# A change to a kernel

A Trainium2 kernel in raw Bass. Each change is traced through the code before it is run; then its result is given, and at the end why.

## The inputs

From the reference program:

~~~python
D_MODEL = 2048
BATCH = 1
SEQ = 256
DEPTH = 2
CHUNK = 64
N_MIXERS = 2
N_ATTN_LAYERS = (DEPTH + 1) // 2
N_CONV_LAYERS = DEPTH // 2
HEAD_DIM = 64
N_Q_HEADS = D_MODEL // HEAD_DIM
N_KV_HEADS = 8
GROUPS = N_Q_HEADS // N_KV_HEADS
WINDOW = 128
WINDOW_CHUNKS = WINDOW // CHUNK
ROPE_THETA = 500000.0
ROT_DIM = HEAD_DIM // 4
ROT_HALF = ROT_DIM // 2
CONV_WIDTH = 31
D_FF = 5632
FFN_CONV_WIDTH = 3
LN_EPS = 1e-5
ALPHA = (2.0 * DEPTH) ** 0.25
BETA = (8.0 * DEPTH) ** -0.25
kernel_name = "hybrid_swa_sink_conformer_convffn_deepnorm"
_drawn_inputs = setup_inputs
def setup_inputs(seed: int = 0) -> dict:
    key = jax.random.key(seed)
    ks = jax.random.split(key, 20)
    f32 = jnp.float32
    d, hd = D_MODEL, N_Q_HEADS * HEAD_DIM
    kvd = N_KV_HEADS * HEAD_DIM
    def nrm(k, shape, scale):
        return jax.random.normal(k, shape, f32) * scale
    return {
        "x": jax.random.normal(ks[0], (BATCH, SEQ, d), f32),
        "attn_wq": nrm(ks[1], (N_ATTN_LAYERS, d, hd), d ** -0.5),
        "attn_wk": nrm(ks[2], (N_ATTN_LAYERS, d, kvd), d ** -0.5),
        "attn_wv": nrm(ks[3], (N_ATTN_LAYERS, d, kvd), d ** -0.5 * BETA),
        "attn_wo": nrm(ks[4], (N_ATTN_LAYERS, hd, d), hd ** -0.5 * BETA),
        "attn_sinks": nrm(ks[5], (N_ATTN_LAYERS, N_Q_HEADS), 0.5),
        "conv_w_in": nrm(ks[6], (N_CONV_LAYERS, d, 2 * d), d ** -0.5),
        "conv_dw": nrm(ks[7], (N_CONV_LAYERS, CONV_WIDTH, d), CONV_WIDTH ** -0.5),
        "conv_norm_g": 1.0 + nrm(ks[8], (N_CONV_LAYERS, d), 0.02),
        "conv_norm_b": nrm(ks[9], (N_CONV_LAYERS, d), 0.02),
        "conv_w_out": nrm(ks[10], (N_CONV_LAYERS, d, d), d ** -0.5 * BETA),
        "ffn_w_up": nrm(ks[11], (DEPTH, d, 2 * D_FF), d ** -0.5),
        "ffn_dw": nrm(ks[12], (DEPTH, FFN_CONV_WIDTH, 2 * D_FF), FFN_CONV_WIDTH ** -0.5),
        "ffn_w_down": nrm(ks[13], (DEPTH, D_FF, d), D_FF ** -0.5 * BETA),
        "norm_g": 1.0 + nrm(ks[14], (DEPTH, 2, d), 0.02),
        "norm_b": nrm(ks[15], (DEPTH, 2, d), 0.02),
    }
def setup_inputs(seed=0):
    import zlib
    import numpy as np
    out = dict(_drawn_inputs(seed))
    spreads = {}
    factors = {'attn_sinks': 199.414,
     'conv_norm_g': 69.848,
     'conv_norm_b': 67.961,
     'attn_wq': 3.494,
     'attn_wk': 3.481,
     'attn_wv': 2.712,
     'attn_wo': 2.69}
    for name, (base, spread) in spreads.items():
        noise = np.random.default_rng([zlib.crc32(name.encode()), seed]).standard_normal(out[name].shape)
        drawn = base * np.exp(spread * noise) if base else spread * noise
        out[name] = __import__('jax').numpy.asarray(drawn.astype(out[name].dtype))
    for name, factor in factors.items():
        out[name] = (out[name] * factor).astype(out[name].dtype)
    return out
~~~

## The kernel

This version passes the check below. Parts that the changes do not touch are left out, as marked.

~~~python
from contextlib import ExitStack
import numpy as np
import concourse.bass as bass
from concourse import mybir
ACT = mybir.ActivationFunctionType
ALU = mybir.AluOpType
AX = mybir.AxisListType
F32 = mybir.dt.float32
F32R = mybir.dt.float32r
P = 128
T = 256
TT = T // P
D = 2048
KD = D // P
F = 5632
KF = F // P
# ... lines 17 to 21 left out
CHUNK = 64
# ... lines 23 to 26 left out
DEPTH = 2
EPS = 1e-5
ALPHA = (2.0 * DEPTH) ** 0.25
SCALE = HD ** -0.5
BANK = 512
SBUF_START = 16512
RING = 4
CE = 1024
HALF = D // 2
AB = 4
BEGUN_TAPS = 2
ACT_TAPS = [4] * (D // P - 2) + [6, 6]
PE_TAPS = [0] * (D // P - 2) + [5, 12]
# ... lines 40 to 48 stand in the diff
for _name, _elements in (("wk", D * KVD), ("wv", D * KVD), ("wq", D * D), ("wo", D * D), ("up0", D * 2 * F),
                         ("down0", F * D), ("w_in", D * 2 * D), ("w_out", D * D), ("up1", D * 2 * F),
                         ("down1", F * D)):
    TURN[_name] = _t
    _t += _elements // (P * CE * RING)
TURNS = _t
def broadcast_rows(vector, n=P):
    return bass.AP(tensor=vector.tensor, offset=vector.offset, ap=[[0, n]] + [list(d) for d in vector.ap[1:]])
def trunk(nc, x_in, wq, wk, wv, wo, sinks, w_in, conv_dw, conv_g, conv_b, w_out, w_up, ffn_dw, w_down,
          norm_g, norm_b, rope, out):
    with ExitStack() as ctx:
        def sem(name):
            return ctx.enter_context(nc.semaphore(name))
# ... lines 62 to 73 left out
        XT_AT = place[0]
        xT = put("xT", [P, KD, 2 * T], F32R)
        HT_AT = place[0]
# ... lines 77 to 94 left out
        TURNED_AT = place[0]
# ... lines 96 to 102 left out
        rows = at("rows", [P, 2, D], F32, XT_AT)
# ... lines 104 to 128 left out
        forms = at("forms", [P, KF // 2 * 8, P], F32, HT_AT)
        forms_hi = at("forms_hi", [P, 2, 7, P], F32R, XT_AT + 16384)
        forms_lo = at("forms_lo", [P, 2, 7, P], F32R, XT_AT + 23552)
        sums = at("sums", [P, 3, BANK], F32, TURNED_AT)
# ... lines 133 to 138 left out
        ps = ctx.enter_context(nc.psum_tensor("ps", [P, 8, BANK], F32))
        raw_landed = [sem(f"raw_landed{s}") for s in range(RING)]
        hi_ready, lo_ready, chunks_done = sem("hi_ready"), sem("lo_ready"), sem("chunks_done")
# ... lines 142 to 149 left out
        rows_landed = [sem(f"rows_landed{i}") for i in range(4)]
# ... lines 151 to 158 left out
        def load(sp, turn, slot, sources):
            if not (isinstance(turn, int) and turn == 0):
                sp.wait_ge(lo_ready, turn * RING + (slot + 1 - RING))
            for i, source in enumerate(sources):
                to = raw[:, slot, i * (CE // 2):(i + 1) * (CE // 2)]
                if len(source.shape) == 3:
                    to = to.rearrange("p (a c) -> p a c", a=source.shape[1])
# ... lines 166 to 175 left out
        SPLIT = {}
        def splits(eng, turn, slots=range(RING)):
            for s in slots:
                (round_hi if eng is SPLIT["act"] else take_lo)(eng, turn, s)
        def split_turns(eng, first, n):
            if n == 1:
                splits(eng, first)
            elif n > 1:
                with eng.Fori(0, n) as r:
                    splits(eng, r + first)
        def rows_chunk(pe, turn, slot, src, parts, first, last, bank_free=None, bank_done=None, middle=None):
# ... lines 187 to 242 left out
        def form_pair(pe, l, h, r):
# ... lines 244 to 252 left out
            form_product(5, buffer, w_hi[:, 2, BANK:CE], w_lo[:, 2, BANK:CE], 1, False, False
                         ).then_inc(chunks_done, 1)
            pe.wait_ge(lo_ready, chunks + 4)
            form_product(1, buffer, w_hi[:, 3, 0:BANK], w_lo[:, 3, 0:BANK], 4, first, last)
            form_product(3, buffer, w_hi[:, 3, BANK:CE], w_lo[:, 3, BANK:CE], 6, first, last
                         ).then_inc(chunks_done, 1)
            pe.wait_ge(sums_split, h * N_FORMS + (n + 1))
            form_product(2, buffer, sums_hi[:, 0], sums_lo[:, 0], 7, first, last)
            form_product(4, buffer, sums_hi[:, 1], sums_lo[:, 1], 5, first, last)
            form_product(6, buffer, sums_hi[:, 2], sums_lo[:, 2], 2, False, False).then_inc(pair_done, 1)
# ... lines 263 to 278 left out
        def groups(pe, name, n_groups, before, start, hi, lo):
            def first_chunk(hi, lo):
# ... lines 281 to 291 left out
                mm.then_inc(chunks_done, 1)
            def group(pair, b, before=None):
                for j in range(KD // 2):
# ... lines 295 to 304 left out
                    for m in range(4):
                        for kk in range(2):
                            k = 2 * j + kk
                            bank = 4 * b + m
# ... lines 309 to 319 left out
                    mm.then_inc(chunks_done, 1)
# ... lines 321 to 337 left out
        def half_loads(sp, name, kt):
            with sp.Fori(0, 2) as h:
                for k in range(kt):
                    v = w_view[name]
                    load(sp, h * (kt // RING) + (TURN[name] + k // RING), k % RING,
                         [v[:, k, bass.ds(h * HALF + n * BANK, BANK)] for n in range(2)])
        def half_loads_k(sp, name, kt):
            with sp.Fori(0, 2) as h:
                with sp.Fori(0, kt // RING) as r:
                    for s in range(RING):
                        v = w_down[int(name[-1])]
# ... lines 349 to 359 stand in the diff
                self.bank_done = sem(f"bank_done{n}")
                self.summed = sem(f"summed{n}")
                self.stats = sem(f"stats{n}")
                self.small = sem(f"small{n}")
# ... lines 364 to 369 left out
        norms = [Norm(n) for n in range(4)]
        res = sem("residual")
# ... lines 372 to 381 left out
        ffn = [Group("_up0"), Group("_up1")]
        in_free = sem("in_free")
        formed = [sem(f"formed{l}") for l in range(DEPTH)]
# ... lines 385 to 391 stand in the diff
        diag_ready, pe_taps_done = sem("diag_ready"), sem("pe_taps_done")
        halves_made, part_sum, taps_begun = sem("halves_made"), sem("part_sum"), sem("taps_begun")
        products_made, products_added = sem("products_made"), sem("products_added")
        NT = 4 * FW
        def ffn_act(a, l, g, b, t0, as_forms):
            s = ffn[l]
            turn = g * 2 + t0
            a.wait_ge(chunks_done, (turn + 2) * RING)
            for side in range(2):
                a.wait_ge(s.free, g * 2 + (side + 1 + 2))
                nc.scalar.activation(cross[:, side], ps[:, 4 * b + 2 * side:4 * b + 2 * side + 2, T:2 * T],
                                     ACT.Copy).then_inc(s.cross, 1)
# ... lines 404 to 409 left out
            if not as_forms:
                a.wait_ge(s.gated, g + 2)
                nc.scalar.activation(hT[:, bass.ds(g * 2, 2), 0:T], up[:, 0], ACT.Copy).then_inc(s.hi, 1)
# ... lines 413 to 420 left out
        def ffn_dve(v, l, g, b, t0, as_forms):
# ... lines 422 to 429 left out
            for j in range(FW):
                for n, (side, m) in enumerate(tiles):
# ... lines 432 to 439 left out
                    else:
                        v.wait_ge(s.taps, g * NT + (4 * j - 2 + n))
                        nc.vector.scalar_tensor_tensor(
                            out=conv[:, side, m, j:T], in0=up[:, side, m, 0:T - j], scalar=tap,
                            in1=conv[:, side, m, j:T], op0=ALU.mult, op1=ALU.add).then_inc(s.taps, 1)
# ... lines 445 to 449 left out
            else:
                nc.vector.tensor_tensor(up[:, 0], act[:], conv[:, 1], ALU.mult).then_inc(s.gated, 1)
# ... lines 452 to 459 left out
        def make_forms(v, l, g, turn):
# ... lines 461 to 463 left out
            nc.vector.tensor_tensor(form(0, 2), act[:, :, 0:P], conv[:, 1, :, 0:P], ALU.mult).then_inc(s.hi, 1)
            nc.vector.tensor_tensor(form(6, 2), act[:, :, P:T], conv[:, 1, :, P:T], ALU.mult).then_inc(s.gated, 1)
# ... lines 466 to 468 left out
            nc.vector.tensor_tensor(form(2), form(7), form(6), ALU.subtract).then_inc(formed[l], 1)
            nc.vector.tensor_tensor(form(3), form(1), form(7), ALU.subtract)
            v.wait_ge(formed[l], g + (-2 * FORMS_FROM))
            nc.vector.tensor_tensor(form(4), form(1), form(2), ALU.subtract).then_inc(formed[l], 1)
            v.wait_ge(formed[l], g + (1 - 2 * FORMS_FROM))
            nc.vector.tensor_tensor(form(5), form(0), form(4), ALU.subtract).then_inc(s.lo, 1)
# ... lines 475 to 500 left out
        def tile_glu(v, u):
            v.wait_ge(sigmoids, u + 1)
            v.wait_ge(chunks_done, (TURN["w_in"] + u + 1) * RING)
# ... lines 504 to 507 left out
        def tile_taps(v, u, between=None, ahead=None):
# ... lines 509 to 512 left out
            for j in range(n):
# ... lines 514 to 526 left out
                nc.vector.scalar_tensor_tensor(out=o if j == n - 1 else halves[i], in0=glu[:, u % 2, j:j + T],
                                               scalar=conv_taps[:, u, j:j + 1], in1=halves[i],
                                               op0=ALU.mult, op1=ALU.add).then_inc(taps, 1)
# ... lines 530 to 538 left out
        def bank_complete(v, s, name, kt, h, b):
            if b < 3:
                v.wait_ge(s.bank_done, 3 * h + b + 1)
            else:
                v.wait_ge(chunks_done, TURN[name] * RING + kt * (h + 1))
        def add_bank(v, n, name, kt, h, b):
            s = norms[n]
# ... lines 546 to 553 stand in the diff
                                           op0=ALU.mult, op1=ALU.add).then_inc(s.summed, 1)
        def stat(v, s, h, b):
            tok, c = b // 2, h * 2 + b % 2
            v.wait_ge(s.summed, 4 * h + b + 2)
            nc.vector.bn_stats(stats[:, tok, c, :], x[:, tok, c * BANK:(c + 1) * BANK]).then_inc(s.stats, 1)
        def deviation(v, s, tok, whole):
# ... lines 560 to 567 left out
            nc.vector.tensor_scalar(newton[:, 1, tok:tok + 1], y, y, var_eps[:, tok:tok + 1], ALU.mult, ALU.mult
# ... lines 569 to 576 left out
            else:
                nc.vector.tensor_scalar(rstd[:, 0, tok:tok + 1], newton[:, 1, tok:tok + 1], 3.0, y, ALU.subtract,
                                        ALU.mult).then_inc(s.small, 1)
# ... lines 580 to 585 left out
        def centre(v, n, tok, c, columns=slice(0, BANK)):
            cols = x[:, tok, c * BANK + columns.start:c * BANK + columns.stop]
            nc.vector.tensor_scalar(cols, cols, mv[:, tok, 0:1], rstd[:, 0, tok:tok + 1],
                                    ALU.subtract, ALU.mult).then_inc(norms[n].centred, 1)
        def shift_first(a, n):
            a.wait_ge(norms[n].small, TOK_STEPS)
            nc.scalar.activation(shift[:, 1:2], mv[:, 0, 0:1], ACT.Copy, scale=-1.0).then_inc(shift_made, 1)
            a.wait_ge(shift_made, 2 * n + 1)
            nc.scalar.activation(shift[:, 0:1], shift[:, 1:2], ACT.Copy, scale=rstd[:, 0, 0:1]).then_inc(shift_made, 1)
        def centre_first(a, n, c):
            a.wait_ge(shift_made, 2 * n + 2)
            cols = x[:, 0, c * BANK:(c + 1) * BANK]
# ... lines 598 to 621 left out
        def turn_job(pe, bank, j, toks=range(TT)):
# ... lines 623 to 628 left out
        def affine(eng, n, j, pair=range(2)):
            s = norms[n]
            eng.wait_ge(s.turned, j + 1)
            if j >= 2:
                eng.wait_ge(s.hi, j)
                eng.wait_ge(s.lo, j)
            for kk in pair:
# ... lines 636 to 638 left out
                to = turned[:, j % 2, kk]
                if j % 2:
                    nc.vector.tensor_scalar(to, src, gain, bias, ALU.mult, ALU.add).then_inc(s.affine_v, 1)
                else:
                    nc.scalar.activation(to, src, ACT.Identity, bias=bias, scale=gain).then_inc(s.affine_a, 1)
        def low(v, n, j, pair=slice(0, 2)):
# ... lines 645 to 650 left out
            nc.vector.tensor_tensor(xT[:, ks, T:2 * T], turned[:, j % 2, pair], hi, ALU.subtract).then_inc(s.lo, 1)
        def high(a, n, j, pair=slice(0, 2)):
            s = norms[n]
            a.wait_ge((s.affine_a, s.affine_v)[j % 2], 2 * (j // 2) + pair.stop)
            nc.scalar.activation(xT[:, 2 * j + pair.start:2 * j + pair.stop, 0:T], turned[:, j % 2, pair], ACT.Copy
                                 ).then_inc(s.hi, 1)
        def turn_act(a, n, between):
            a.wait_ge(norms[n].turned, 1)
            for k in range(2):
                nc.scalar.activation(xT[:, k, 0:T], ps[:, 4, k * T:(k + 1) * T], ACT.Identity,
                                     bias=norm_cols[:, 4 + n, k:k + 1], scale=norm_cols[:, n, k:k + 1]
                                     ).then_inc(norms[n].hi, 1)
            affine(a, n, 0)
            for j in range(1, KD // 2):
                if j % 2 == 0:
                    affine(a, n, j)
                high(a, n, j)
                between(j)
# ... lines 669 to 674 stand in the diff
                                               in1=rows[:, 0, c * BANK:(c + 1) * BANK], op0=ALU.mult, op1=ALU.mult
                                               ).then_inc(res, 1)
            for tok in range(TT):
                cols = x[:, tok, c * BANK:(c + 1) * BANK]
                v.wait_ge(res, n * 16 + 4 * c + tok + 1)
                nc.vector.tensor_tensor(cols, cols, rows[:, 1, c * BANK:(c + 1) * BANK], ALU.add
                                        ).then_inc(res, 1)
        def out_phase(eng, after_half, update=None):
            n = KD // RING
            for h in range(2):
                first = TURN["w_out"] + h * n
                if h == 1:
                    turn = first + 1
                    if update is not None:
                        for c in range(2, 4):
                            splits(eng, turn, [c - 2])
                            update(c)
                        splits(eng, turn, range(2, RING))
                        eng.wait_ge(res, 2 * 16)
                        turn += 1
                    split_turns(eng, turn, first + n - turn)
# ... lines 696 to 706 stand in the diff
            if i >= 1:
                a.wait_ge(pair_done, i)
            a.wait_ge(sums_made, 3 * (i + 1))
            nc.scalar.activation(sums_hi[:], sums[:], ACT.Copy).then_inc(sums_rounded, 1)
        def forms_dve(v, l, turn, r, i):
# ... lines 712 to 715 left out
            if i >= 1:
                v.wait_ge(sums_split, i)
            nc.vector.tensor_tensor(sums[:, 0], b11, b12, ALU.add).then_inc(sums_made, 1)
            nc.vector.tensor_tensor(b12, b12, b22, ALU.add).then_inc(column_sum, 1)
            v.wait_ge(sums_made, 3 * i + 1)
            nc.vector.tensor_tensor(sums[:, 1], sums[:, 0], b22, ALU.add).then_inc(sums_made, 1)
            v.wait_ge(sums_made, 3 * i + 2)
# ... lines 723 to 768 stand in the diff
        sc_done, mx_done, neg_max, sink_shift = sem("sc_done"), sem("mx_done"), sem("neg_max"), sem("sink_shift")
        exp_done, den_step, norm_done = sem("exp_done"), sem("den_step"), sem("norm_done")
        pT_turned, pT_ready, o_done, o_hi, o_lo = (sem("pT_turned"), sem("pT_ready"), sem("o_done"), sem("o_hi"),
                                                   sem("o_lo"))
# ... lines 773 to 776 left out
        CORE = TURN["wq"] * RING + KD
        def in_half(h, u):
            return HALF_UNITS * h <= u < HALF_UNITS * (h + 1)
        def slots(h):
            at_, found = 2, []
            for i in range(HALF_UNITS + (3, 2)[h]):
                n = 2 if h == 0 and i in (1, 3, 5) else 1
                found.append((HALF_UNITS * h + i, list(range(at_, at_ + n))))
                at_ += n
            return found
        HEADS = [TT * (k // 2 // 2 * 2) + TT + k // 2 % 2 + 1 if k % 2 == 0 else 0 for k in range(KD)]
        def rotate(v, view, tok, i, landed):
# ... lines 789 to 794 left out
            nc.vector.tensor_tensor(rot[:, 0, 0:h], view[:, :, 0:ROT], c, ALU.mult).then_inc(rot_step, 1)
# ... lines 796 to 820 left out
        def _(sp):
            def kv_load(name, j):
                load(sp, TURN[name] + j // RING, j % RING, [w_view[name][:, 2 * j + kk, :] for kk in range(2)])
            def x_load(i):
                for tok in range(TT):
                    cols = slice(i * BANK if i else T, (i + 1) * BANK)
                    sp.dma_start(x[:, tok, cols], x_in[0, tok * P:(tok + 1) * P, cols]).then_inc(x_landed[i], 16)
# ... lines 828 to 854 left out
        def _(pool):
# ... lines 856 to 871 left out
            pool.dma_start(sink[:], broadcast_rows(sinks)).then_inc(sink_landed, 16)
# ... lines 873 to 877 left out
            def first_low(n, name):
                turn = TURN[name]
                pool.wait_ge(lo_ready, turn * RING)
                for slot in range(2):
                    pool.wait_ge(hi_ready, turn * RING + slot + 1)
# ... lines 883 to 889 stand in the diff
            pool.wait_ge(lo_ready, (first + 1) * RING)
            def w_in_lows(turn, slots=range(RING)):
                for slot in slots:
                    pool.wait_ge(hi_ready, turn * RING + (slot + 1))
                    nc.gpsimd.tensor_tensor(w_lo[:, slot, :], raw[:, slot, :], w_hi[:, slot, :].bitcast(F32),
                                            ALU.subtract).then_inc(lo_ready, 1)
# ... lines 896 to 904 left out
            made, summed = 4 * (KD - 2), 2 * (KD - 2)
            for i in range(2):
# ... lines 907 to 910 left out
                pool.wait_ge(products_added, summed + 3 * i + 1)
                nc.gpsimd.tensor_tensor(products[:, 0:2], products[:, 0:2], products[:, 4:6], ALU.add
                                        ).then_inc(products_added, 1)
                pool.wait_ge(products_added, summed + 3 * i + 2)
                nc.gpsimd.tensor_tensor(added[:], products[:, 0], products[:, 1], ALU.add).then_inc(products_added, 1)
# ... lines 916 to 926 stand in the diff
                nc.gpsimd.tensor_tensor(x[:, 0, cols], x[:, 0, cols], rows[:, 0, cols], ALU.mult
                                        ).then_inc(first_gain, 1)
                pool.wait_ge(first_gain, c + 1)
                nc.gpsimd.tensor_tensor(x[:, 0, cols], x[:, 0, cols], rows[:, 1, cols], ALU.add
                                        ).then_inc(first_out, 1)
        @block.scalar
        def _(a):
            SPLIT["act"] = a
# ... lines 935 to 947 left out
            for t in range(2, TURN["wq"] + 1):
                if t == TURN["wq"]:
                    splits(a, t, range(RING - 1))
                    for tok in range(TT):
                        if tok == 0:
                            a.wait_ge(kv_bank_done, 2)
                        else:
                            a.wait_ge(chunks_done, TURN["wq"] * RING)
                        nc.scalar.activation(v_tok[:, tok], ps[:, 2 + tok, :], ACT.Copy).then_inc(v_copied, 1)
                    splits(a, t, [RING - 1])
                else:
                    splits(a, t)
                    if t == TURN["wv"]:
                        for tok in range(TT):
                            if tok == 0:
                                a.wait_ge(kv_bank_done, 1)
                            else:
                                a.wait_ge(chunks_done, TURN["wv"] * RING)
                            nc.scalar.activation(k_tok[:, tok], ps[:, tok, :], ACT.Copy).then_inc(copied, 1)
            splits(a, TURN["wq"] + 1)
            for i in range(TT):
                a.wait_ge(qk_turned, i + 1)
                nc.scalar.activation(kT[:, :, i * P:(i + 1) * P],
                                     ps[:, 4 + i, :].rearrange("p (g t) -> p g t", g=4), ACT.Copy).then_inc(qk_ready, 1)
            nc.scalar.preload_act_table(ACT.Exp)
            split_turns(a, TURN["wq"] + 2, 2)
            def q_out(h, b):
# ... lines 975 to 977 left out
                else:
                    a.wait_ge(chunks_done, TURN["wq"] * RING + KD * (h + 1))
                nc.scalar.activation(q_tok[:, tok, i].rearrange("p g e d -> p e g d"),
                                     ps[:, b, :].rearrange("p (e g d) -> p e g d", e=2, g=GR),
                                     ACT.Copy).then_inc(copied, 1)
# ... lines 983 to 1008 left out
            at_ = CORE
            for h in range(2):
# ... lines 1011 to 1019 left out
                at_ = start + 5
                for u, chunks in slots(h):
# ... lines 1022 to 1025 left out
                    his(at_, start + chunks[-1] + 4)
                    at_ = start + chunks[-1] + 4
            heads_out(len(UNITS) - 1)
            his(at_, CORE + 2 * KD)
            def between_hi(turn, n):
                def between(j):
                    if 1 <= j <= 2:
                        splits(a, turn, [j + 1])
                    elif 4 <= j < (5 if n == 1 else 3 + RING):
                        splits(a, turn + 1, [j - 4])
                return between
            def norm_act(n):
                def after(h, turn):
                    s = norms[n]
                    if h == 0:
                        splits(a, turn)
# ... lines 1042 to 1049 stand in the diff
                    if n < 3:
                        splits(a, turn, [0])
                    root(a, s.small, s.std, slice(0, 1), 1)
                    if n < 3:
# ... lines 1054 to 1057 left out
                    if n == 3:
                        a.wait_ge(first_known, 1)
                        for c in range(4):
                            cols = x[:, 0, c * BANK:(c + 1) * BANK]
                            nc.scalar.activation(cols, cols, ACT.Identity, bias=shift[:, 0:1],
                                                 scale=rstd[:, 0, 0:1]).then_inc(first_centred, 1)
                        root(a, s.small, s.std, slice(1, 2), TOK_STEPS + 1)
# ... lines 1065 to 1078 left out
            def ffn_phase(l):
# ... lines 1080 to 1082 left out
                for of, to in FORM_RANGES:
                    with a.Fori(of, to) as pair:
                        for b in range(2):
                            ffn_act(a, l, pair * 2 + b, b, t0, of == FORMS_FROM and b == 1)
            ffn_phase(0)
            down_phase(a, 0, norm_act(1))
            a.wait_ge(chunks_done, TURN["w_in"] * RING)
# ... lines 1090 to 1095 left out
                splits(a, TURN["w_in"] + u + 2, range(RING - 1))
            tile_sigmoid(a, KD - 1)
            tile_products(a, KD - 1)
            splits(a, TURN["w_out"], [RING - 1])
# ... lines 1100 to 1106 stand in the diff
                a.wait_ge(c_norm, i + 1)
                if i >= 2:
                    a.wait_ge(s_lo, i - 1)
                at_ = 2 * (i % 2)
# ... lines 1111 to 1113 left out
                for kk, k in enumerate(ks):
                    nc.scalar.activation(silu_out[:, at_ + kk], conv_out[:, k], ACT.Silu,
                                         bias=conv_cols[:, 1, k:k + 1], scale=conv_cols[:, 0, k:k + 1]
                                         ).then_inc(c_silu, 1)
                if i >= 2:
                    a.wait_ge(c_silu, ks[-1] + 1)
                    nc.scalar.activation(hT[:, ks[0]:ks[-1] + 1, 0:T], silu_out[:, at_:at_ + len(ks)], ACT.Copy
# ... lines 1121 to 1128 left out
        def _(v):
# ... lines 1130 to 1137 left out
            for j in range(KD // 2):
                v.wait_ge(x_hi, j + 1)
                nc.vector.tensor_tensor(xT[:, 2 * j:2 * j + 2, T:2 * T],
                                        ps[:, 4 + j % 4, :].rearrange("p (k t) -> p k t", k=2),
                                        xT[:, 2 * j:2 * j + 2, 0:T].bitcast(F32), ALU.subtract).then_inc(x_lo, 1)
# ... lines 1143 to 1153 left out
            cols = norm_cols[:].rearrange("p a t -> p (a t)")
            nc.vector.tensor_scalar(cols[:, 0:P // 2], ps[:, 4, 0:P // 2], -0.5, None, ALU.mult).then_inc(vectors_ready, 1)
            nc.vector.tensor_copy(cols[:, P // 2:P], ps[:, 4, P // 2:P]).then_inc(vectors_ready, 1)
# ... lines 1157 to 1164 left out
            nc.vector.tensor_scalar(neg_sink[:], sink[:], -1.0, None, ALU.mult).then_inc(sinks_negated, 1)
# ... lines 1166 to 1169 left out
            def peak(u):
# ... lines 1171 to 1178 left out
                nc.vector.scalar_tensor_tensor(out=sm[:, 2], in0=sm[:, 0], scalar=-SCALE, in1=neg_sink[:, heads],
                                               op0=ALU.mult, op1=ALU.min).then_inc(neg_max, 1)
                v.wait_ge(neg_max, u + 1)
                nc.vector.tensor_tensor(sm[:, 3], sink[:, heads], sm[:, 2], ALU.add).then_inc(sink_shift, 1)
            def normalise(u):
                sm = smalls[:, u % AB]
                v.wait_ge(exp_done, 5 * (u + 1))
                if UNITS[u][1] == 0:
                    nc.vector.scalar_tensor_tensor(out=sm[:, 6], in0=sm[:, 4], scalar=key_weight[:], in1=sm[:, 5],
                                                   op0=ALU.mult, op1=ALU.add).then_inc(den_step, 1)
# ... lines 1189 to 1214 left out
            at_ = CORE
            for h in range(2):
# ... lines 1217 to 1223 left out
                at_ = start + 4
                for u, chunks in slots(h):
# ... lines 1226 to 1232 left out
                    if not odd:
                        los(at_, start + chunks[-1] + 3)
# ... lines 1235 to 1238 left out
                    if odd:
                        los(at_, start + chunks[-1] + 3)
                    at_ = start + chunks[-1] + 3
            heads_low(len(UNITS) - 1)
            los(at_, CORE + 2 * KD)
            def norm_dve(n, name, kt, free=None):
                s = norms[n]
                def add(h, b):
# ... lines 1247 to 1263 stand in the diff
                        add(h, b)
                        stat(v, s, h, b)
                    v.wait_ge(s.stats, 6)
                    deviation(v, s, 0, n == 3)
                    if n == 3:
                        nc.vector.scalar_tensor_tensor(out=shift[:, 0:1], in0=mv[:, 0, 0:1], scalar=-1.0,
                                                       in1=rstd[:, 0, 0:1], op0=ALU.mult, op1=ALU.mult
                                                       ).then_inc(first_known, 1)
                    add(h, 2)
                    stat(v, s, h, 2)
                    add(h, 3)
                    stat(v, s, h, 3)
                    if n < 3:
                        v.wait_ge(s.summed, 9)
# ... lines 1278 to 1361 left out
            nc.vector.tensor_tensor(newton[:, 0], rstd[:, 1], rstd[:, 1], ALU.mult).then_inc(c_small, 1)
            v.wait_ge(c_small, 5)
            nc.vector.tensor_tensor(newton[:, 1], newton[:, 0], var_eps[:], ALU.mult).then_inc(c_small, 1)
            v.wait_ge(c_small, 6)
            nc.vector.scalar_tensor_tensor(out=rstd[:, 0], in0=newton[:, 1], scalar=3.0, in1=rstd[:, 1],
                                           op0=ALU.subtract, op1=ALU.mult).then_inc(c_small, 1)
            v.wait_ge(c_small, 7)
            nc.vector.tensor_tensor(shift[:], mv[:, :, 0], rstd[:, 0], ALU.mult).then_inc(c_shift, 1)
            def c_step(i):
# ... lines 1371 to 1375 left out
                nc.vector.tensor_tensor(o, o, scale, ALU.mult).then_inc(c_scaled, 1)
# ... lines 1377 to 1381 left out
            for i, ks in enumerate(S_STEPS):
# ... lines 1383 to 1386 left out
                at_, h = 2 * (i % 2), hT[:, ks[0]:ks[-1] + 1]
                nc.vector.tensor_tensor(h[:, :, T:2 * T], silu_out[:, at_:at_ + len(ks)], h[:, :, 0:T].bitcast(F32),
                                        ALU.subtract).then_inc(s_lo, 1)
                for chunk in w_out_chunks(i):
                    if chunk == 2:
                        v.wait_ge(lo_ready, TURN["w_out"] * RING + 2)
                    if chunk >= 2:
                        take_lo(v, TURN["w_out"] + chunk // RING, chunk % RING)
            for c in range(2):
                residual_piece(v, 1, c)
            v.wait_ge(res, 16 + 8)
            out_phase(v, norm_dve(2, "w_out", KD, ffn[1].free), lambda c: residual_piece(v, 1, c))
            ffn_phase(1)
            def finish(c):
                cols = slice(c * BANK, (c + 1) * BANK)
                v.wait_ge(res, 3 * 16 + c + 1)
                nc.vector.scalar_tensor_tensor(out=x[:, 1, cols], in0=ps[:, c, :], scalar=rstd[:, 0, 1:2],
# ... lines 1404 to 1410 stand in the diff
                nc.vector.scalar_tensor_tensor(out=ps[:, c, :], in0=x[:, 1, cols], scalar=mv[:, 1, 0:1],
                                               in1=ps[:, 4 + c, :], op0=ALU.subtract, op1=ALU.mult
                                               ).then_inc(res, 1)
# ... lines 1414 to 1417 left out
            cols, of_bank = slice(D - BANK // 2, D), slice(BANK // 2, BANK)
            nc.vector.scalar_tensor_tensor(out=ps[:, 0, of_bank], in0=x[:, 0, cols], scalar=-2.0, in1=ps[:, 7, of_bank],
                                           op0=ALU.mult, op1=ALU.mult).then_inc(res, 1)
            v.wait_ge(res, 3 * 16 + 5)
            nc.vector.tensor_tensor(x[:, 0, cols], ps[:, 0, of_bank], rows[:, 1, cols], ALU.add).then_inc(second_out, 1)
        @block.tensor
        def _(pe):
# ... lines 1425 to 1437 left out
            def first_kv_chunk():
# ... lines 1439 to 1447 left out
                mm.then_inc(chunks_done, 1)
# ... lines 1449 to 1494 left out
            def key_range(i, e, t, upper):
                at_ = t * P - CHUNK + CHUNK * upper
# ... lines 1497 to 1499 left out
            def score_pair(u):
# ... lines 1501 to 1505 left out
                for g in range(GR):
                    for e in range(2):
                        for upper in range(2):
                            o = ps[64 * upper:64 * upper + 64, 4 + e, g * P:(g + 1) * P]
                            at_ = t * P + CHUNK * upper
# ... lines 1511 to 1593 left out
            def unit_product(u, q, kk, side, of_w, of_x):
                k, col = 4 * q + kk, side * (CE // 2) + kk * P
                w = w_hi if of_w == "hi" else w_lo
                columns = slice(0, T) if of_x == "hi" else slice(T, 2 * T)
# ... lines 1598 to 1722 left out
~~~

## The check

Each version is built for the chip and then run in the instruction-level simulator with its race detector on. The run must end, and the outputs must be finite and agree with the reference within bounds. A version can fail by a data race, a semaphore race, a deadlock, NaN or inf, wrong values, a read of memory that it has not written, or a refusal by the build. The simulator fills memory that was never written with NaN and refuses most reads of bytes that still belong to an earlier tile. The race detector takes semaphore waits and drains, with what follows from them, as order. Queue order serves between TensorE's matmuls and transposes, except in the row-tile case below; on another engine it does not order a compute instruction's write after an earlier compute instruction's read, whatever the distance. It also counts as data races, when nothing orders them, two engines on one PSUM bank and 32-partition quadrant, reads included; two matmuls from different row tiles of one tiling mode into one bank and quadrant; and two Pool instructions in which different Q7 cores both read or both write the same 16 partitions, the cores being counted from each operand's start partition. A wait on an engine's compute instruction covers its earlier compute instructions. Most reads of SBUF or PSUM bytes last written under another tensor's name are refused, padding included.

## Change 1, to the kernel above

~~~diff
--- before.py
+++ after.py
@@ -40,9 +40,9 @@
 DVE_TAPS = [CW - BEGUN_TAPS - a - p for a, p in zip(ACT_TAPS, PE_TAPS)]
 BEHIND_GLU = 6
 HALF_UNITS = NKV * TT // 2
-FORMS_FROM, FORMS_TO = 4, 10
+FORMS_FROM, FORMS_TO = 3, 10
 N_FORMS = FORMS_TO - FORMS_FROM
-CORRECTIONS = 11
+CORRECTIONS = 8
 FORM_RANGES = [(0, FORMS_FROM), (FORMS_FROM, FORMS_TO), (FORMS_TO, KF // RING)]
 TURN = {}
 _t = 0
@@ -349,11 +349,15 @@
                         rowsv = v[bass.ds(r * (RING * P) + s * P, P), bass.ds(h * HALF, HALF)]
                         load(sp, h * (kt // RING) + r + TURN[name], s,
                              [rowsv[:, n * BANK:(n + 1) * BANK] for n in range(2)])
-        def load_rows(eng, n, name):
-            eng.wait_ge(chunks_done, TURN[name] * RING)
+        def load_rows(eng, n, columns):
             for i, v in enumerate((norm_g, norm_b)):
-                eng.dma_start(rows[:, i, :], broadcast_rows(v[n // 2, n % 2:n % 2 + 1])
+                eng.dma_start(rows[:, i, columns], broadcast_rows(v[n // 2, n % 2:n % 2 + 1, columns])
                               ).then_inc(rows_landed[n], 16)
+        def load_down_rows(pool, n, name):
+            pool.wait_ge(chunks_done, TURN[name] * RING)
+            load_rows(pool, n, slice(0, HALF))
+            pool.wait_ge(chunks_done, (TURN[name] + FORMS_FROM + 1) * RING)
+            load_rows(pool, n, slice(HALF, D))
         class Norm:
             def __init__(self, n):
                 self.n = n
@@ -385,7 +389,7 @@
         forms_rounded, forms_split = sem("forms_rounded"), sem("forms_split")
         sums_made, column_sum = sem("sums_made"), sem("column_sum")
         sums_rounded, sums_split, pair_done = sem("sums_rounded"), sem("sums_split"), sem("pair_done")
-        corrected = sem("corrected")
+        first_kept, corrected = sem("first_kept"), sem("corrected")
         gate_products = sem("gate_products")
         sigmoids, glu_done, pads_made = sem("sigmoids"), sem("glu_done"), sem("pads_made")
         taps, tile_done = sem("taps"), sem("tile_done")
@@ -546,8 +550,8 @@
             tok, c = b // 2, h * 2 + b % 2
             cols = x[:, tok, c * BANK:(c + 1) * BANK]
             bank_complete(v, s, name, kt, h, b)
-            if n % 2 == 1:
-                v.wait_ge(corrected, ((n - 1) + h + 1) * CORRECTIONS + 1)
+            if n % 2 == 1 and h == 1:
+                v.wait_ge(corrected, (n + 1) * CORRECTIONS + 1)
                 nc.vector.tensor_tensor(cols, cols, ps[:, b, :], ALU.add).then_inc(s.summed, 1)
                 return
             nc.vector.scalar_tensor_tensor(out=cols, in0=cols, scalar=ALPHA, in1=ps[:, b, :],
@@ -669,6 +673,8 @@
         def residual_piece(v, n, c):
             if c == 0:
                 v.wait_ge(rows_landed[n], 32)
+            if c == 2 and n != 1:
+                v.wait_ge(rows_landed[n], 64)
             for tok in range(TT):
                 cols = x[:, tok, c * BANK:(c + 1) * BANK]
                 nc.vector.scalar_tensor_tensor(out=cols, in0=cols, scalar=-0.5,
@@ -696,11 +702,13 @@
                 after_half(h, first + n)
         def forms_act(a, l, turn, r, i):
             splits(a, turn, [0, 1])
-            if i >= 2:
+            if r > FORMS_FROM + 1:
                 a.wait_ge(pair_done, i - 1)
+            elif i >= 2:
+                a.wait_ge(pair_done, i)
             g = 2 * r + 1
             a.wait_ge(ffn[l].lo, g + 2)
-            nc.scalar.activation(forms_hi[:, i % 2], forms[:, 8 * g:8 * g + 7, :], ACT.Copy).then_inc(forms_rounded, 1)
+            nc.scalar.activation(forms_hi[:, r % 2], forms[:, 8 * g:8 * g + 7, :], ACT.Copy).then_inc(forms_rounded, 1)
             splits(a, turn, [2])
             a.wait_ge(column_sum, i + 1)
             splits(a, turn, [3])
@@ -723,46 +731,81 @@
             nc.vector.tensor_tensor(sums[:, 2], sums[:, 1], b21, ALU.add).then_inc(sums_made, 1)
             v.wait_ge(forms_rounded, i + 1)
             g = 2 * r + 1
-            nc.vector.tensor_tensor(forms_lo[:, i % 2], forms[:, 8 * g:8 * g + 7, :], forms_hi[:, i % 2].bitcast(F32),
+            nc.vector.tensor_tensor(forms_lo[:, r % 2], forms[:, 8 * g:8 * g + 7, :], forms_hi[:, r % 2].bitcast(F32),
                                     ALU.subtract).then_inc(forms_split, 1)
             splits(v, turn, [2, 3])
             v.wait_ge(sums_rounded, i + 1)
             nc.vector.tensor_tensor(sums_lo[:], sums[:], sums_hi[:].bitcast(F32), ALU.subtract
                                     ).then_inc(sums_split, 1)
-        def correct(v, h, i):
+        def keep_first(a, i):
+            a.wait_ge(pair_done, (i + 1) * N_FORMS)
+            a.wait_ge(sums_split, (i + 1) * N_FORMS)
+            nc.scalar.activation(sums[:, 0], ps[:, 4, :], ACT.Copy).then_inc(first_kept, 1)
+        def correct(v, l, h):
             def block(tok, n):
                 return x[:, tok, h * HALF + n * BANK:h * HALF + (n + 1) * BANK]
             x11, x12, x21, x22 = block(0, 0), block(0, 1), block(1, 0), block(1, 1)
             p1, r6, p7, r5 = (ps[:, bank, :] for bank in range(4, 8))
+            i = 2 * l + h
+            at_ = i * CORRECTIONS + 1
+            def onto(to, part, op, first):
+                if first and h == 1:
+                    step = nc.vector.scalar_tensor_tensor(out=to, in0=to, scalar=ALPHA, in1=part, op0=ALU.mult, op1=op)
+                else:
+                    step = nc.vector.tensor_tensor(to, to, part, op)
+                step.then_inc(corrected, 1)
             v.wait_ge(pair_done, (i + 1) * N_FORMS)
-            at_ = i * CORRECTIONS + 1
-            for to, bank in ((x11, p1), (x12, r6), (x21, p1), (x22, r6)):
-                nc.vector.scalar_tensor_tensor(out=to, in0=to, scalar=ALPHA, in1=bank, op0=ALU.mult, op1=ALU.add
-                                               ).then_inc(corrected, 1)
-            for n, (to, bank, op, after) in enumerate((
-                    (x12, p1, ALU.subtract, 2), (x21, r6, ALU.subtract, 3), (x22, p1, ALU.subtract, 4),
-                    (x12, r5, ALU.add, 5), (x21, p7, ALU.add, 6), (x22, r5, ALU.add, 7), (x22, p7, ALU.subtract, 10))):
-                v.wait_ge(corrected, at_ + after)
-                nc.vector.tensor_tensor(to, to, bank, op).then_inc(corrected, 1)
+            v.wait_ge(sums_split, (i + 1) * N_FORMS)
+            if h == 0:
+                v.wait_ge(norms[2 * l + 1].summed, 5)
+            else:
+                v.wait_ge(res, 32 * l + 16)
+            onto(x11, p1, ALU.add, True)
+            v.wait_ge(first_kept, i + 1)
+            nc.vector.tensor_tensor(sums[:, 0], r6, sums[:, 0], ALU.subtract).then_inc(corrected, 1)
+            v.wait_ge(corrected, at_ + 2)
+            nc.vector.tensor_tensor(sums[:, 1], r5, sums[:, 0], ALU.add).then_inc(corrected, 1)
+            onto(x21, sums[:, 0], ALU.subtract, True)
+            v.wait_ge(corrected, at_ + 3)
+            onto(x12, sums[:, 1], ALU.add, True)
+            onto(x22, sums[:, 1], ALU.add, True)
+            v.wait_ge(corrected, at_ + 4)
+            onto(x21, p7, ALU.add, False)
+            v.wait_ge(corrected, at_ + 6)
+            onto(x22, p7, ALU.subtract, False)
         def down_phase(eng, l, after_half, update=None):
             n = KF // RING
             for h in range(2):
                 first, i = TURN[f"down{l}"] + h * n, 2 * l + h
                 if h == 0:
                     splits(eng, first + 2, [3])
-                    for c in range(RING):
-                        if update is not None:
-                            update(c)
-                        splits(eng, first + 3, [c])
-                    split_turns(eng, first + RING, FORMS_FROM - RING)
+                    if update is not None:
+                        update(0)
+                        update(1)
+                elif update is None:
+                    keep_first(eng, i - 1)
+                    split_turns(eng, first + 1, FORMS_FROM - 1)
                 else:
-                    split_turns(eng, first + 1, FORMS_FROM - 1)
+                    s = norms[2 * l + 1]
+                    splits(eng, first + 1, [0])
+                    correct(eng, l, 0)
+                    splits(eng, first + 1, [1])
+                    eng.wait_ge(corrected, 2 * l * CORRECTIONS + CORRECTIONS + 1)
+                    for b in range(4):
+                        stat(eng, s, 0, b)
+                    splits(eng, first + 1, [2, 3])
+                    update(2)
+                    splits(eng, first + 2, [0])
+                    update(3)
+                    splits(eng, first + 2, [1, 2, 3])
                 for r in range(FORMS_FROM, FORMS_TO):
-                    (forms_act if eng is SPLIT["act"] else forms_dve)(eng, l, first + r, r,
-                                                                      i * N_FORMS + r - FORMS_FROM)
+                    (forms_act if update is None else forms_dve)(eng, l, first + r, r, i * N_FORMS + r - FORMS_FROM)
                 split_turns(eng, first + FORMS_TO, n - FORMS_TO)
-                if eng is not SPLIT["act"]:
-                    correct(eng, h, i)
+                if h == 1:
+                    if update is None:
+                        keep_first(eng, i)
+                    else:
+                        correct(eng, l, 1)
                 after_half(h, first + n)
         rotated, qk_turned, qk_ready = sem("rotated"), sem("qk_turned"), sem("qk_ready")
         rot_step, copied = sem("rot_step"), sem("copied")
@@ -883,7 +926,7 @@
                     nc.gpsimd.tensor_tensor(w_lo[:, slot, :], raw[:, slot, :], w_hi[:, slot, :].bitcast(F32),
                                             ALU.subtract).then_inc(lo_ready, 1)
             first_low(0, "up0")
-            load_rows(pool, 0, "down0")
+            load_down_rows(pool, 0, "down0")
             first_low(1, "w_in")
             first = TURN["w_in"]
             pool.wait_ge(norms[1].lo, KD // 2 + 1)
@@ -916,11 +959,14 @@
                 if i == 0:
                     w_in_lows(first + KD, (0, 1))
             first_low(2, "up1")
-            load_rows(pool, 2, "down1")
+            load_down_rows(pool, 2, "down1")
             pool.wait_ge(res, 3 * 16)
             for i, v in enumerate((norm_g, norm_b)):
-                pool.dma_start(rows[:, i, :], broadcast_rows(v[1, 1:2])).then_inc(rows_landed[3], 16)
-            pool.wait_ge(rows_landed[3], 32)
+                for c in range(4):
+                    cols = slice(c * BANK, (c + 1) * BANK)
+                    pool.wait_ge(chunks_done, (TURN["down1"] + KF // RING + FORMS_FROM + 3 * i + c) * RING)
+                    pool.dma_start(rows[:, i, cols], broadcast_rows(v[1, 1:2, cols])).then_inc(rows_landed[3], 16)
+            pool.wait_ge(rows_landed[3], 128)
             for c in range(4):
                 cols = slice(c * BANK, (c + 1) * BANK if c < 3 else D - BANK // 2)
                 pool.wait_ge(first_centred, c + 1)
@@ -1042,8 +1088,8 @@
                         nc.scalar.preload_act_table(ACT.Sqrt)
                         return
                     if n == 3:
-                        a.wait_ge(rows_landed[3], 32)
-                        for c, past in enumerate((7, 6, 11, 10)):
+                        a.wait_ge(rows_landed[3], 128)
+                        for c, past in enumerate((1, 2, 8, 3)):
                             a.wait_ge(corrected, 3 * CORRECTIONS + 1 + past)
                             nc.scalar.activation(ps[:, 4 + c, :], rows[:, 0, c * BANK:(c + 1) * BANK], ACT.Copy,
                                                  scale=-0.5).then_inc(gain_kept, 1)
@@ -1100,7 +1146,8 @@
             for to, scale in ((neg_half, -0.5), (half, 0.5)):
                 nc.scalar.activation(to[:], ident[:], ACT.Copy, scale=scale).then_inc(halves_made, 1)
             nc.scalar.preload_act_table(ACT.Sqrt)
-            load_rows(a, 1, "w_out")
+            a.wait_ge(chunks_done, TURN["w_out"] * RING)
+            load_rows(a, 1, slice(0, D))
             root(a, c_small, c_std, slice(0, TT), TT)
             nc.scalar.preload_act_table(ACT.Silu)
             for i, ks in enumerate(S_STEPS):
@@ -1247,17 +1294,21 @@
                     add_bank(v, n, name, kt, h, b)
                 def after(h, turn):
                     if h == 0:
+                        if n % 2 == 1:
+                            v.wait_ge(res, 16 * n - 8)
                         add(h, 0)
                         add(h, 1)
-                        stat(v, s, h, 0)
-                        stat(v, s, h, 1)
+                        if n % 2 == 0:
+                            stat(v, s, h, 0)
+                            stat(v, s, h, 1)
                         splits(v, turn, [0])
                         add(h, 2)
                         splits(v, turn, [1])
                         add(h, 3)
                         splits(v, turn, [2])
-                        stat(v, s, h, 2)
-                        stat(v, s, h, 3)
+                        if n % 2 == 0:
+                            stat(v, s, h, 2)
+                            stat(v, s, h, 3)
                         splits(v, turn, [3])
                         return
                     for b in (0, 1):
@@ -1404,7 +1455,7 @@
                                                in1=rows[:, 1, cols], op0=ALU.mult, op1=ALU.add
                                                ).then_inc(second_out, 1)
             down_phase(v, 1, norm_dve(3, "down1", KF), lambda c: residual_piece(v, 2, c))
-            v.wait_ge(rows_landed[3], 32)
+            v.wait_ge(rows_landed[3], 128)
             v.wait_ge(gain_kept, 4)
             for c in range(4):
                 cols = slice(c * BANK, (c + 1) * BANK)
~~~

### Trace

1. The hunks, in order.
 - Constants: `FORMS_FROM` 4 to 3, so `N_FORMS` = 7; `CORRECTIONS` 11 to 8.
 - `load_rows` takes columns; new `load_down_rows` loads `rows` in two halves on `rows_landed[n]`.
 - New semaphore `first_kept`.
 - `add_bank`: odd n at h == 0 scales by ALPHA itself and no longer waits on `corrected`.
 - `residual_piece`: c == 2 waits for 64.
 - `forms_act`, `forms_dve`: buffer `r % 2`, new `pair_done` waits.
 - `keep_first` (ACT, bank 4 to `sums[:, 0]`); `correct` rewritten in 8 steps through `sums`.
 - `down_phase`: half 0's correction moves into half 1; half 1's follows its last turn.
 - Pool: `rows` loads for norm 3 become eight DMAs, target 128.
 - ACT `gain_kept` copies wait for (1, 2, 8, 3).
 - ACT loads norm 1's rows whole.
 - `norm_dve`: statistics of half 0 move for odd n; new `res` wait.
 - Final DVE wait is 128.

2. Is the count of corrections right? Steps: x11 (1), sums0 = r6 − p1 (2), sums1 = r5 + sums0 (3), x21 (4), x12 (5), x22 (6), x21 with p7 (7), x22 with p7 (8). That is 8. The old code waits at `(..)*CORRECTIONS + 1` for all steps, so one increment precedes the first set; `at_` = 1, 9, 17, 25 continues that. Each read of `sums[:, 0]` waits at_+2, each of `sums[:, 1]` waits at_+3, and the second x21 and x22 updates wait at_+4 and at_+6.

3. Are the values preserved? Old x22: +r6 −p1 +r5 −p7; new: +sums1 −p7, equal. Old x21: +p1 −r6 +p7; new: −sums0 +p7, equal. x12: r6 − p1 + r5, equal. For h == 0 ALPHA comes from `add_bank`, and `correct` waits `summed, 5`, as `stat` does for bank 3 (4h+b+2 = 5). For h == 1 the first `onto` of each block scales, and `add_bank` then waits `(n + 1) * CORRECTIONS + 1`, 17 for n = 1, which is at_ + 8 for i = 1.

4. Can 32 on `rows_landed[0]` be met by the second half's DMAs? Pool issues those after `chunks_done >= (TURN + 4) * 4`, when turn 3 is multiplied. That turn needs DVE's splits in `forms_dve` at r = 3, which follow `update(0)` and its wait for 32. The mixture cannot occur. The wait for 64 is the full total. Norm 1 has 32, and `n != 1` skips the 64.

5. Norm 3's loads: turns 14, 15, 16, 17, 17, 18, 19, 20 of 22, after `res >= 48`, which `update(3)` reaches around turn 13. There is no cycle, and 8 × 16 = 128 agrees with the three new waits. `rows` covers XT_AT to +16384, and `forms_hi` begins at +16384, so no bytes overlap.

6. Form buffers: r = 9 uses buffer 1 and the next half's r = 3 uses buffer 1 too. At i = 7, r = 3, the wait is `pair_done, 7`, so the preceding pair is complete. At r = 5, i = 2, `pair_done, 1` covers r = 3. Whether the TensorE side picks its buffer by r or by i lies in lines 244 onward, left out. The same holds for its wait before overwriting banks 4 to 7 in half 1.

7. `keep_first` against `correct`, half 0. ACT reads bank 4 in `nc.scalar.activation(sums[:, 0], ps[:, 4, :], ...)`. DVE reads bank 4 in `onto(x11, p1, ALU.add, True)`, which stands before `v.wait_ge(first_kept, i + 1)`. Are these ordered? ACT in h == 1 runs `keep_first(eng, i - 1)` and then the splits of `first + 1`. DVE runs `splits(eng, first + 1, [0])` before `correct(eng, l, 0)`. A low part subtracts the high part that ACT makes, so that split must follow ACT's instruction, and a wait on that instruction covers the earlier `keep_first`. `take_lo` is not printed, but the Pool form waits `hi_ready` for the same reason. Half 0 is ordered.

8. The same pair in half 1, l = 0, i = 1. ACT's queue: `split_turns(first + 10, 1)`, then `keep_first(a, 1)` with waits `pair_done >= 14` and `sums_split >= 14`. DVE's queue: the same last split, then `correct(v, 0, 1)` with waits `pair_done >= 14`, `sums_split >= 14`, `res >= 16`, and then the x11 update from bank 4. DVE's last split depends on ACT's last high part, which precedes `keep_first`, so it says nothing about `keep_first` itself. `sums_split >= 14` comes from DVE's turn r = 9, and `pair_done` from TensorE. The `first_kept` wait comes only after the x11 instruction. In the other direction ACT never waits on `corrected` before `keep_first`. Neither order is enforced.

9. Does a pair of reads matter? The Trainium skill's PSUM page says that two engines on one bank and quadrant at once collide, with ScalarE read against VectorE read included; the check counts it too. Both instructions span all 128 partitions of bank 4. Both become ready at about the same time, after the last pair and last turn. This is a race in half 1 of both layers.

10. A second place: after `keep_first(a, 3)`, `norm_act(3)` writes `ps[:, 4, :]` once `corrected >= 3*8 + 1 + 1`. That value is reached by the x11 step, which does not wait on `first_kept`. ACT's write of bank 4 therefore has no completion wait on ACT's own earlier read of it, and queue order does not serve there. Unprinted lines 1042 to 1049 hold no shown closer. For banks 5, 6 and 7, the last reads are steps 2, 8 and 3, which match (2, 8, 3).

11. `sums[:, 0]` written by ACT: DVE's last reads of `sums` are covered by `sums_split`, and ACT's own earlier read into `sums_hi` precedes `sums_rounded`, on which DVE's split waits. The overwrite closes. Operands in `correct` take at most one PSUM tensor each: r6 with `sums`, r5 with `sums`, x with p1 or p7. All legal.

12. Weighing: arithmetic, counts, row loads and deadlock paths hold. The certain fault is the unordered ACT and DVE access to bank 4 at the end of half 1 in layer 0, met before the similar write in layer 1. The forecast is a data race through a PSUM bank conflict; the remaining doubt is mainly in unprinted lines.

Verdict before the run: it fails with a data race (chance of passing: 7 in 100).

### Result

The version failed with a data race.

~~~text
PsumBankConflict: PSUM bank conflict (core 0): DVE READ(ps) and the earlier Activation READ(ps) both use PSUM bank 4, partitions 0-31, and nothing orders them: the earlier instruction is Activation instruction #608 and engine DVE is only synchronized with Activation instructions through #607.
Prior Instruction I-2818 : ACT Activation wait:S[sums_split]>=14 out=[dt.float32@sums_100_set:[[1536, 128], [1, 512]]] in=[dt.float32@ps_set+2048:[[4096, 128], [1, 512]], 0, 1, 0] func=ActivationFunctionType.Copy  update:S[first_kept]++1
Current Instruction I-6382 : DVE TensorScalarPtr wait:S[residual]>=16 out=[dt.float32@x_49_set+1024:[[4096, 128], [1, 512]]] in=[dt.float32@x_49_set+1024:[[4096, 128], [1, 512]], 1.4142135623730951, dt.float32@ps_set+2048:[[4096, 128], [1, 512]]] op0=AluOpType.mult reverse0=False op1=AluOpType.add reverse1=False apply_transpose=False is_tensor_scalar_addr=False is_scalar_tensor_tensor=True is_tensor_tensor_scan=False negate_second_output=False  update:S[corrected]++1
~~~

## Trying a fix

Steps 8 and 9 found this: Activation #608, I-2818, is `keep_first` reading bank 4; DVE I-6382, waiting for residual 16, is half 1's x11 update, synchronized only through #607. Moving the `first_kept` wait before x11 orders both halves and also closes step 10's read-before-write.

~~~diff
--- before.py
+++ after.py
@@ -761,6 +761,6 @@
             else:
                 v.wait_ge(res, 32 * l + 16)
+            v.wait_ge(first_kept, i + 1)
             onto(x11, p1, ALU.add, True)
-            v.wait_ge(first_kept, i + 1)
             nc.vector.tensor_tensor(sums[:, 0], r6, sums[:, 0], ALU.subtract).then_inc(corrected, 1)
             v.wait_ge(corrected, at_ + 2)
~~~

DVE now reads bank 4 only after `keep_first` completes, and the first `corrected` step carries that order to ACT's later `gain_kept` write. `keep_first` waits only for `pair_done` and `sums_split`, both produced before `correct`, so no cycle appears. Counts, values and space stay unchanged. The remaining risk is a second fault behind the first, chiefly in the left-out TensorE buffer choice and bank waits, or in layer 1; a pass is the more likely result. Chance of passing: 80 in 100.

The patched version passed the check.

The run confirms that ordering x11 behind `first_kept` removes the conflict, and no later fault appeared; the patched version was not run on a chip. The move cures the fault. It gives up only the chance for x11 to overlap the `keep_first` copy. Half 0 already passed in the failing run, likely by step 7's split. That step 10's overwrite was itself a fault remains untested alone. The forecast's doubt about TensorE concerned left-out lines.

## Why change 1 failed

The rule is in the check and on the Trainium skill's PSUM page: ScalarE and VectorE reads of one bank and quadrant collide. Before the change no ACT copy stood there; DVE alone read the pair's banks for the correction. Where the reads overlap, the chip reports an error and mostly returns wrong data, so it would be harmed too.

The trace in hindsight. The forecast before the run was right, and steps 8 and 9 decided it. Step 2 is false in "Each read of `sums[:, 0]` waits at_+2": the r6 subtraction also reads it, after `first_kept`. Step 10 is false in "Unprinted lines 1042 to 1049": they stand in the diff, and show only the `rows_landed` and `corrected` waits. Its second place, ACT overwriting bank 4 after 3 * 8 + 1 + 1 = 26, was not reached in the failing run. The patched version keeps that count, but x11 now reaches it behind `first_kept`, so ACT's own read is complete first. Steps 6 and 7 leaned on left-out lines (TensorE's buffer choice and bank waits, `take_lo`). The patched version's pass shows no fault in what step 6 left open, in the simulator. It does not test step 7, because the moved wait orders half 0 by itself; what supports step 7 is that the failing run got past half 0 without a report.

To carry over. When a change gives a second engine a read of a PSUM bank, check that each access by another engine to the same bank and quadrant, a read included, is ordered before or after it by a wait or a chain of waits, and check the last half separately where no later weight split supplies the order.
